# A change to a kernel

A Trainium2 kernel in raw Bass. Each change is traced through the code before it is run; then its result is given, and at the end why.

## The inputs

From the reference program:

~~~python
D_MODEL = 1024
BATCH = 1
SEQ = 256
DEPTH = 2
GRID_W = 64
CTX_LEN = 256
N_MOD = 9
D_FF = 2816
EPS = 1e-6
ROPE_BASE = 10000.0
RET_WIDTH = D_MODEL // 2
RET_HEADS = 4
RET_HEAD_DIM = RET_WIDTH // RET_HEADS
RET_CHUNK = 128
S5_WIDTH = D_MODEL - RET_WIDTH
S5_GROUP = 16
S5_GROUPS = S5_WIDTH // S5_GROUP
S5_STATE = 64
S5_DT_MIN = 0.001
S5_DT_MAX = 0.1
AB_IN_WIDTH = 4 * RET_WIDTH + S5_WIDTH
NA_HEADS = 16
NA_HEAD_DIM = D_MODEL // NA_HEADS
NA_KH_MAX = 8
NA_KW = 16
NA_QBLOCK_W = 16
NA_KSPAN_W = 2 * NA_KW
NEG_INF = -1e30
kernel_name = "hybrid_retention_s5_natten_macaron_dit"
~~~

The reference program's inputs, by name, type and shape:

~~~text
x: float32 [1, 256, 1024]
c: float32 [1, 1024]
ctx: float32 [1, 256, 1024]
c_ctx: float32 [1024]
w_mod: float32 [2, 1024, 9216]
b_mod: float32 [2, 9216]
norm_g: float32 [2, 3, 1024]
ffn_w1: float32 [2, 2, 1024, 5632]
ffn_w2: float32 [2, 2, 2816, 1024]
w_in_ab: float32 [1, 1024, 2560]
w_out_ab: float32 [1, 1024, 1024]
ret_decay_logit: float32 [1, 2, 4]
s5_lam_re: float32 [1, 2, 32, 64]
s5_lam_im: float32 [1, 2, 32, 64]
s5_log_dt: float32 [1, 2, 32]
s5_b_re: float32 [1, 2, 32, 64, 16]
s5_b_im: float32 [1, 2, 32, 64, 16]
s5_c_re: float32 [1, 2, 32, 16, 64]
s5_c_im: float32 [1, 2, 32, 16, 64]
s5_d: float32 [1, 512]
s5_glu_w: float32 [1, 512, 512]
s5_glu_b: float32 [1, 512]
na_w_qkv: float32 [1, 1024, 3072]
na_w_o: float32 [1, 1024, 1024]
na_rpb: float32 [1, 16, 15, 31]
final_g: float32 [1024]
~~~

## The kernel

This version passes the check below. Parts that the changes do not touch are left out, as marked.

~~~python
from contextlib import ExitStack
import numpy as np
import concourse.bass as bass
from concourse import mybir
F32 = mybir.dt.float32
F32R = mybir.dt.float32r
ALU = mybir.AluOpType
ACT = mybir.ActivationFunctionType
AX = mybir.AxisListType
P = 128
D = 1024
KT = D // P
NCTX = 256
NLAT = 256
T = NCTX + NLAT
# ... lines 16 to 35 left out
BASE, SIZE, ORDER = {}, {}, []
_n = 0
for _name, _count in SEGMENTS:
    BASE[_name], SIZE[_name] = _n, _count
    ORDER.append(_name)
    _n += _count
TILES = _n
MOD_BESIDE = {"ffn0.up0": (8, 2, 1, 5), "ffn0.down0": (18, 1, 0, 4), "ffn0.up1": (22, 2, 0, 5),
              "ffn1.up0": (32, 2, 1, 5), "ffn1.down0": (42, 1, 0, 4), "ffn1.up1": (46, 2, 0, 5),
              "ffn2.up0": (56, 2, 1, 5), "ffn2.down0": (66, 1, 0, 4), "ffn2.up1": (70, 2, 0, 1)}
MOD_LOADS = {}
_at = [0, 0]
for _name in ORDER:
    if _name in MOD_BESIDE:
        MOD_LOADS[_name] = tuple(_at)
# ... lines 51 to 56 stand in the diff
MAGIC = 1.5 * 2 ** 23
LN2_HI, LN2_LO = 0.693359375, -2.12194440e-4
TWO_PI = float(np.nextafter(np.float32(2 * np.pi), np.float32(0)))
# ... lines 60 to 91 left out
def weight_tiles(x):
    tiles = np.zeros((TILES, P, 2048), np.float32)
# ... lines 94 to 102 left out
    w_in = column_tiles(x["w_in_ab"][0], 256)
    put("s5_in", w_in[8:])
    put("ret_in", w_in[:8])
    put("glu", column_tiles(x["s5_glu_w"][0], 256))
    put("ab_out", column_tiles(x["w_out_ab"][0], 256))
    qkv = column_tiles(x["na_w_qkv"][0], 256)
    for n, segment in enumerate(("na_q", "na_k", "na_v")):
        put(segment, qkv[4 * n:4 * n + 4])
    put("na_out", column_tiles(x["na_w_o"][0], 256))
    return tiles
def laid_out(x):
    out = {"tiles": weight_tiles(x)}
    out["h"] = np.concatenate([x["ctx"][0], x["x"][0]]).T.reshape(KT, P, T).transpose(1, 0, 2)
    cond = np.stack([x["c_ctx"], x["c"][0]])
    out["cond"] = np.repeat(cond.reshape(1, 2 * D), P, 0)
    out["columns"] = np.concatenate(
# ... lines 119 to 124 stand in the diff
                      .reshape(KT, P, KT, 2 * P))
    def by_state(a):
        return a.reshape(2, 16, 2, 64).transpose(2, 3, 1, 0).reshape(P, 32)
    dt = np.repeat(x["s5_log_dt"][0][:, :, None], 64, 2)
    out["s5_rows"] = np.stack([by_state(a) for a in (x["s5_lam_re"][0], x["s5_lam_im"][0], dt)], 1).reshape(P, 96)
    skip = np.zeros((32, 16, 32), np.float32)
    skip[np.arange(32), :, np.arange(32)] = x["s5_d"][0].reshape(16, 32).T
    out["s5_skip"] = skip.reshape(32, 512)
    b = np.stack([x["s5_b_re"][0], x["s5_b_im"][0]]).reshape(2, 2, 16, 2, 64, 16)
    out["s5_b"] = b.transpose(3, 4, 0, 2, 1, 5).reshape(P, 1024)
    c = np.stack([x["s5_c_re"][0], x["s5_c_im"][0]]).reshape(2, 2, 16, 2, 16, 64)
    out["s5_c"] = c.transpose(3, 5, 0, 2, 1, 4).reshape(P, 1024)
    out["decay"] = np.repeat(x["ret_decay_logit"][0].reshape(1, 8), P, 0)
    p, hd, r, c = np.ogrid[0:P, 0:NH, 0:6, 0:GRID_W]
    at = hd * RELH * RELW + (5 - p // GRID_W + r) * RELW - 48 + p % GRID_W + c
    rpb = x["na_rpb"].reshape(-1)
# ... lines 141 to 146 stand in the diff
        def sbuf(name, shape, dt=F32, scope=ctx):
            return scope.enter_context(nc.sbuf_tensor(name, shape, dt))
        const = sbuf("const", [P, C_END])
# ... lines 150 to 159 left out
        w_raw = sbuf("w_raw", [P, 2, 2048])
        w_hi = sbuf("w_hi", [P, 2, 2048], F32R)
        w_lo = sbuf("w_lo", [P, 2, 2048], F32R)
# ... lines 163 to 171 left out
        sq = sbuf("sq", [P, 2, T])
        sq_acc = sbuf("sq_acc", [P, T])
        stat = sbuf("stat", [P, 2 * 2 * 2 * (P + 1)])
        scaled = sbuf("scaled", [P, 2, T])
        normed = sbuf("normed", [P, 2, T])
# ... lines 177 to 243 left out
        const_in, ident_in, columns_in, cond_in = sem("const_in"), sem("ident_in"), sem("columns_in"), sem("cond_in")
        set_done = sem("set_done")
        cond_ready = sem("cond_ready")
        w_in = [sem("w_in0"), sem("w_in1")]
        hi_ready, lo_ready = sem("hi_ready"), sem("lo_ready")
        pe_done = sem("pe_done")
        ps_free = [sem("ps_free0"), sem("ps_free1")]
        mod_in = [sem("mod_in0"), sem("mod_in1")]
        h_in = [sem(f"h_in{n}") for n in range(KT // 2)]
        start_in = [sem(f"start_in{n}") for n in range(KT)]
        start_even, start_hi, start_lo = sem("start_even"), sem("start_hi"), sem("start_lo")
        start_product, start_copied, start_turned = sem("start_product"), sem("start_copied"), sem("start_turned")
        start_gain = sem("start_gain")
        mod_summed, mod_ready = sem("mod_summed"), sem("mod_ready")
        sil_ready, g_split = sem("sil_ready"), sem("g_split")
        sq_ready, sq_summed = sem("sq_ready"), sem("sq_summed")
        total_ready, std_ready = sem("total_ready"), sem("std_ready")
        rstd_ready, rstd_spread = sem("rstd_ready"), sem("rstd_spread")
        scaled_ready, a_hi_ready = sem("scaled_ready"), sem("a_hi_ready")
        a_ready, gain_ready = sem("a_ready"), sem("gain_ready")
        half_done, h_half, sq_part, half_summed = sem("half_done"), sem("h_half"), sem("sq_part"), sem("half_summed")
        open_hi, open_lo = sem("open_hi"), sem("open_lo")
        g_hi_ready, normed_lat = sem("g_hi_ready"), sem("normed_lat")
        dve_chain = sem("dve_chain")
        final_ready = sem("final_ready")
        s5_sem = {n: sem("s5_" + n) for n in (
# ... lines 270 to 272 left out
        ret_sem = {n: sem("ret_" + n) for n in (
            "loads", "gam_in", "qk", "swapped", "rope", "gam", "exp1", "slope", "least", "cross", "exp2", "mask", "s", "p", "o",
            "osq", "kept", "gated", "sum", "std", "rstd", "spread", "mixed", "cast", "mix", "y_split", "ymix")}
        na_sem = {n: sem("na_" + n) for n in (
# ... lines 277 to 282 stand in the diff
        FFN_AT = [slice(t0, T) for t0 in FFN_T0[:3]] + [LAST_AT]
        NORM_T0 = (0, 0, 0, 0, 0, NCTX, NCTX)
        AFTER_NORM = ("ffn0.up0", "s5_in", "ffn1.up0", "ffn2.up0", "na_k", "ffn3.up0")
        def width(segment):
            if "down" in segment:
                return BLOCKS[int(segment[-1])] * P
            return 4 * 256 if segment == "glu" else 2048
        def g_base(segment):
            return 22 * int(segment[3]) + (BLOCKS[0] if segment.endswith("1") else 0)
        def segment_of(n):
            for s in ORDER:
                if BASE[s] <= n < BASE[s] + SIZE[s]:
# ... lines 295 to 326 left out
        prob = [scaled[:, 0], scaled[:, 1], normed[:, 0], normed[:, 1]]
        decay_of = [sq[:]] + [decay[:, n] for n in range(3)]
        cross_of = [prod[:, 0:512]] + [cross[:, n] for n in range(3)]
        ahead = [scaled[:, 0], scaled[:, 1], normed[:, 0], normed[:, 1]]
        hsq = [sq[:, 0], sq[:, 1], normed[:, 0], normed[:, 1]]
# ... lines 332 to 334 left out
        def early(value, n):
            return isinstance(value, int) and value < n
        def mod_at(segment, it, slot):
            first, per, begin, count = MOD_BESIDE.get(segment, (0, 0, 0, 0))
            if slot >= per or early(it, begin):
                return None
# ... lines 341 to 346 stand in the diff
            return j // 2, j % 2, 2 * (j % 2)
        def q_(name):
# ... lines 349 to 366 left out
        def mixer_loads(sp, segment):
            if segment == "ffn0.down0":
                sp.dma_start(pt[:, 0:3, :].rearrange("p a c -> p (a c)"), i["s5_rows"]).then_inc(s5_sem["rows"], 16)
                sp.dma_start(lgam, i["decay"]).then_inc(ret_sem["gam_in"], 16)
            if segment == "ret_in":
                sp.wait_ge(pe_done, BASE["s5_in"])
                sp.dma_start(lag[:], i["lags"]).then_inc(ret_sem["loads"], 16)
                sp.wait_ge(s5_sem["b"], 2)
                sp.dma_start(skip[:].rearrange("p q c -> p (q c)"), i["s5_skip"]).then_inc(s5_sem["skip"], 16)
            if segment == "ffn1.up0":
                sp.wait_ge(ret_sem["ymix"], 4)
                sp.dma_start(cond[:].rearrange("p v c -> p (v c)"), i["cond"]).then_inc(cond_in, 16)
            if segment in BIAS_BESIDE:
                sp.wait_ge(pe_done, BASE["na_k"])
                n = 8 * BIAS_BESIDE.index(segment)
                sp.dma_start(bias[:, n:n + 8].rearrange("p h r c -> p (h r c)"), i["na_bias"][:, n * 384:(n + 8) * 384]
                             ).then_inc(na_sem["bias"], 16)
        @block.sync
        def _(sp):
            def fetch_mod(segment, it, slot):
                u = mod_at(segment, it, slot)
                if u is None:
                    return
                per, begin = MOD_BESIDE[segment][1:3]
                sp.wait_ge(mod_ready, u if per == 1 or early(it, begin + 1) else u - 1)
                src = i["w_mod"][bass.ds(u, 1)].rearrange("a p c -> (a p) c")
                sp.dma_start(mod_raw[:, slot].rearrange("p a c -> p (a c)"), src).then_inc(mod_in[slot], 16)
            def fetch_weights(n, size, slot):
                if not early(n, 2):
# ... lines 396 to 404 stand in the diff
                        fetch_weights(n + 1, width(segment), 1 - slot)
# ... lines 406 to 411 stand in the diff
            sp.dma_start(columns[:], i["columns"]).then_inc(columns_in, 16)
            for n in range(KT // 2):
                sp.dma_start(h[:, 2 * n:2 * n + 2, :].rearrange("p k t -> p (k t)"),
                             i["h"][:, 2 * n:2 * n + 2, :].rearrange("p k t -> p (k t)")).then_inc(h_in[n], 16)
            sp.dma_start(const[:, C_IDENT:C_IDENT + P], i["const"][:, C_IDENT:C_IDENT + P]).then_inc(ident_in, 16)
# ... lines 417 to 422 left out
                fetch_start(m)
            sp.dma_start(const[:, P:C_END], i["const"][:, P:C_END]).then_inc(const_in, 16)
# ... lines 425 to 430 stand in the diff
                    sp.wait_ge(mod_ready, FIRST_UNITS)
                if segment == "ffn0.down1":
# ... lines 433 to 440 stand in the diff
            for k in range(KT):
                sp.wait_ge(final_ready, k + 1)
                sp.dma_start(out[k], out_t[:, k, :]).then_inc(out_stored, 16)
# ... lines 444 to 454 stand in the diff
                def finish(it, slot):
                    act.wait_ge(pe_done, BASE[segment] + 2 * it + slot + 1)
                    nc.scalar.activation(sil[:, slot, t0:T], ps[slot][:, 0, t0:T], ACT.Silu).then_inc(sil_ready, 1)
                    act.wait_ge(ps_free[slot], BASE[segment] // 2 + it + 1)
                    g = g_hi[:, bass.ds(2 * it + slot, 1), FFN_AT[int(segment[3])]].rearrange("p a t -> p (a t)")
                    nc.scalar.activation(g, gated[:, slot, t0:T], ACT.Copy).then_inc(g_hi_ready, 1)
                def body(it, last):
                    for slot in range(2):
# ... lines 463 to 468 stand in the diff
                    finish(0, 1)
# ... lines 470 to 476 stand in the diff
                t0 = NORM_T0[k_norm]
                per = 1 if "down" in last_h_tile(k_norm) else 2
# ... lines 479 to 484 left out
                nc.scalar.activation(sq[:, slot, t0:T], h[:, bass.ds(k, 1), t0:T].rearrange("p a t -> p (a t)"),
                                     ACT.Square).then_inc(sq_ready, 1)
            def down(segment):
                nxt = segment_of(BASE[segment] + SIZE[segment])
                k_norm = NORM_BESIDE.get(segment)
                tiles = SIZE[segment]
                def step(t, slot, first=False):
                    if segment == "ab_out" and t == 0:
                        pass
                    elif not (isinstance(t, int) and t == tiles - 1):
                        split_hi(BASE[segment] + t + 1, width(segment), 1 - slot)
                    elif nxt:
                        split_hi(BASE[segment] + t + 1, width(nxt), 0)
                    if k_norm and not first:
                        if "down" in segment:
                            square(k_norm, t - 1, 1 - slot)
                        else:
# ... lines 502 to 517 stand in the diff
                        prepare(0)
                else:
                    for t in range(tiles):
                        step(t, t % 2, t == 0)
            def halved_norm(k_norm):
                n = BASE[AFTER_NORM[k_norm]]
                last = range(norm_first(k_norm), KT)
                def square_half(k, half):
# ... lines 526 to 531 left out
                    ins = nc.scalar.activation(sq[:, k % 2, b:e], h[:, k, b:e], ACT.Square)
# ... lines 533 to 542 left out
                nc.scalar.activation(warm[:], eps[:], ACT.Sqrt)
                for k in last:
                    square_half(k, 0)
                root(0)
                for k in range(3):
                    high(k, 0)
                act.wait_ge(w_in[1], 8 * (n + 2))
                act.wait_ge(pe_done, n)
                nc.scalar.activation(w_hi[:, 1, 0:1024], w_raw[:, 1, 0:1024], ACT.Copy).then_inc(open_hi, 1)
                for k in last:
                    square_half(k, 1)
                high(3, 0)
                nc.scalar.activation(w_hi[:, 1, 1024:2048], w_raw[:, 1, 1024:2048], ACT.Copy).then_inc(hi_ready, 1)
# ... lines 556 to 577 left out
            def begin():
                def start_rows(m):
# ... lines 580 to 582 left out
                    nc.scalar.activation(start_row[:, m % 2, :], bank[m % 2][:, 0:2 * P], ACT.Copy).then_inc(start_copied, 1)
# ... lines 584 to 588 left out
                for n in range(KT // 2):
# ... lines 590 to 592 left out
                    nc.scalar.activation(scaled[:, n % 2, :], h[:, 2 * n, :], ACT.Square).then_inc(start_even, 1)
# ... lines 594 to 596 left out
                act.wait_ge(w_in[0], 16)
                nc.scalar.activation(w_hi[:, 0, 0:512], w_raw[:, 0, 0:512], ACT.Copy).then_inc(start_hi, 1)
                nc.scalar.activation(w_hi[:, 0, 512:2048], w_raw[:, 0, 512:2048], ACT.Copy).then_inc(hi_ready, 1)
# ... lines 600 to 627 left out
                    nc.scalar.activation(lg[2], lg[1], ACT.Ln, bias=ones[:, 0:1]).then_inc(ret_sem["exp1"], 1)
            def mixer0():
                S, R = s5_sem, ret_sem
# ... lines 631 to 638 stand in the diff
                            ins = nc.scalar.activation(
                                us[32 * s:32 * s + 32, 8 * j + q:8 * j + q + 5:4, :],
                                ps[j][32 * q:32 * q + 32, :, s::4], ACT.Copy)
                    ins.then_inc(S["us_act"], 1)
                def evacuate(j):
                    n = base + j
                    act.wait_ge(pe_done, n + 1)
                    p = ps[j % 2]
                    if j < 4:
                        nc.scalar.activation(qk[:, 2 * j:2 * j + 2, :], p[:, :, :], ACT.Copy).then_inc(R["qk"], 1)
                    elif j < 6:
                        nc.scalar.activation(vtok[:, :, (j - 4) * 256:(j - 3) * 256],
                                             p.rearrange("p a (b c) -> p (a b) c", b=2), ACT.Copy).then_inc(ps_free[j % 2], 1)
# ... lines 652 to 688 left out
                def turned(pair):
                    act.wait_ge(S["turned"], pair + 1)
                    nc.scalar.activation(vt[:, pair % 2].rearrange("p a b -> p (a b)"), bank[1 + pair % 2][:],
                                         ACT.Copy).then_inc(S["vt"], 1)
                def kernel_rows(pair):
# ... lines 694 to 697 left out
                    for s in range(4):
                        at = 224 * ql + 32 * (3 - s)
                        ins = nc.scalar.activation(kt[32 * s:32 * s + 32, b % 2, ql, :], ps_sum[0:32, at:at + P], ACT.Copy)
# ... lines 701 to 706 left out
                                                   bank[0][32 * t:32 * t + 32, q * P:(q + 1) * P], ACT.Gelu_apprx_tanh)
                    ins.then_inc(S["gelu"], 1)
                angles(0)
# ... lines 710 to 716 stand in the diff
                turned(1)
                def slopes(hd):
                    act.wait_ge(R["loads"], 16)
                    act.wait_ge(R["gam"], 2)
                    act.wait_ge(S["v" if hd == 0 else "y"], 16)
                    nc.scalar.activation(decay_of[hd][:, 0, :], lag[:], ACT.Copy, scale=lg[4][:, 4 + hd:5 + hd]).then_inc(R["slope"], 1)
# ... lines 723 to 728 left out
                def keep(hd):
                    act.wait_ge(R["o"], hd + 1)
                    nc.scalar.activation(hsq[hd], ps_sum[:], ACT.Square).then_inc(R["osq"], 1)
                    nc.scalar.activation(heads[:, hd, :], ps_sum[:], ACT.Copy).then_inc(R["kept"], 1)
                def sigmoids(j):
                    act.wait_ge(pe_done, BASE["glu"] + j + 1)
# ... lines 735 to 738 left out
                for b in range(8):
                    if b:
# ... lines 741 to 747 stand in the diff
                        turned(2 * b + 2)
                        turned(2 * b + 3)
# ... lines 750 to 780 left out
                for hd in range(4):
                    act.wait_ge(R["mixed"], hd + 1)
                    nc.scalar.activation(a_hi[:, 4 + hd, :], heads[:, hd, :], ACT.Copy).then_inc(R["cast"], 1)
                down("ab_out")
            def mixer1():
                N = na_sem
                norm(4)
                for segment in ("na_k", "na_q", "na_v"):
                    for j in range(4):
# ... lines 790 to 792 left out
                        act.wait_ge(pe_done, n + 1)
# ... lines 794 to 815 left out
                def copy_turned(j):
# ... lines 817 to 820 left out
                    nc.scalar.activation(prob_t[:, at:at + 2, :], ps[1][:, :, :], ACT.Copy).then_inc(N["copied"], 1)
                def high(tile):
                    act.wait_ge(N["o"], 4 * tile + 4)
                    nc.scalar.activation(
                        a_hi[:, tile, LAST_AT].rearrange("p (r c) -> p r c", c=GRID_W),
                        bank[tile % 2][:, 0:NLAT].rearrange("p (r c) -> p r c", c=GRID_W)[:, :, ::-1],
                        ACT.Copy).then_inc(N["hi"], 1)
# ... lines 828 to 849 left out
        def _(dve):
            chain = [0]
            def link(ins):
# ... lines 853 to 862 stand in the diff
                    c, v = n // 2, n % 2
                    if between and n == 2:
# ... lines 865 to 870 left out
                at = bass.ds(2 * u, 2)
# ... lines 872 to 882 left out
            def up(segment):
                t0 = FFN_T0[int(segment[3])]
                opens = segment in AFTER_NORM
# ... lines 886 to 889 left out
                def low(j, slot):
                    dve.wait_ge(g_hi_ready, g_base(segment) + j + 1)
                    hi, lo = [x[:, bass.ds(j, 1), FFN_AT[int(segment[3])]].rearrange("p a t -> p (a t)") for x in (g_hi, g_lo)]
                    nc.vector.tensor_tensor(lo, gated[:, slot, t0:T], hi.bitcast(F32), ALU.subtract).then_inc(g_split, 1)
                def body(it, last):
                    for slot in range(2):
                        nxt = width(segment) if not (last and slot) else width(segment_of(BASE[segment] + SIZE[segment]))
                        def between():
                            if not early(2 * it + slot, 1):
                                low(2 * it + slot - 1, 1 - slot)
# ... lines 900 to 905 stand in the diff
                    low(0, 0)
                    gating(0, 1)
                else:
# ... lines 909 to 915 stand in the diff
            def residual(n, slot, at, pair, t0, gated_by=gate):
                dve.wait_ge(pe_done, n + 1)
                for m in range(pair):
                    for half, b, e in halves(t0):
                        ins = nc.vector.scalar_tensor_tensor(
                            h[:, bass.ds(at + m, 1), b:e].rearrange("p a t -> p (a t)"),
                            ps[slot][:, m, b:e], gated_by[:, half, bass.ds(at + m, 1)],
                            h[:, bass.ds(at + m, 1), b:e].rearrange("p a t -> p (a t)"), ALU.mult, ALU.add)
                ins.then_inc(ps_free[slot], 1)
            def down(segment):
# ... lines 926 to 932 left out
                nxt = segment_of(BASE[segment] + SIZE[segment])
                def body(it, last):
                    for slot in range(2):
                        n = BASE[segment] + 2 * it + slot
                        def between():
                            if not (last and slot):
                                split_lo(n + 1, width(segment), 1 - slot)
                            elif nxt:
                                split_lo(n + 1, width(nxt), 1 - slot)
                        mod_beside(segment, it, slot, between)
                        if segment == "ffn0.down1" and 2 * it + slot < KT - 1:
                            prepare(2 * it + slot + 1)
                        if segment == "ffn0.down0" and last and slot:
# ... lines 946 to 951 stand in the diff
                else:
                    with dve.Fori(0, SIZE[segment] // 2 - 1) as it:
                        body(it, False)
                body(SIZE[segment] // 2 - 1, True)
            def halved_norm(k_norm):
# ... lines 957 to 965 left out
                def root_mean_half(half):
# ... lines 967 to 970 left out
                    parts = bank[half][:, 0:12].rearrange("p (n t) -> p t n", t=4)
# ... lines 972 to 975 left out
                def scale(k, half):
                    b, e = HALVES[half][1:]
                    if k >= 4:
                        dve.wait_ge(a_ready, made(k_norm, k - 4, half))
                    nc.vector.scalar_tensor_tensor(ahead[k % 4][:, b:e], h[:, k, b:e], gain[:, half, k:k + 1],
                                                   bank[half][:, b:e], ALU.mult, ALU.mult).then_inc(scaled_ready, 1)
                def low(k, half):
                    b, e = HALVES[half][1:]
                    dve.wait_ge(a_hi_ready, made(k_norm, k, half))
                    nc.vector.scalar_tensor_tensor(a_lo[:, k, b:e], ahead[k % 4][:, b:e],
                                                   modv[:, col(k_norm, 0) + k, half:half + 1],
                                                   a_hi[:, k, b:e].bitcast(F32), ALU.add, ALU.subtract).then_inc(a_ready, 1)
# ... lines 988 to 1002 left out
                dve.wait_ge(pe_done, n)
# ... lines 1004 to 1007 left out
                nc.vector.tensor_tensor(w_lo[:, 1, 0:1024], w_raw[:, 1, 0:1024], w_hi[:, 1, 0:1024].bitcast(F32),
                                        ALU.subtract).then_inc(open_lo, 1)
                low(3, 0)
                root_mean_half(1)
                dve.wait_ge(hi_ready, n + 2)
                nc.vector.tensor_tensor(w_lo[:, 1, 1024:2048], w_raw[:, 1, 1024:2048], w_hi[:, 1, 1024:2048].bitcast(F32),
                                        ALU.subtract).then_inc(lo_ready, 1)
# ... lines 1015 to 1021 left out
            def norm(k_norm):
# ... lines 1023 to 1034 left out
                def scale(k):
                    if k >= 4:
                        dve.wait_ge(a_ready, KT * PART_BASE[k_norm] + k - 3)
# ... lines 1038 to 1044 left out
                for k in range(KT):
                    dve.wait_ge(a_hi_ready, KT * PART_BASE[k_norm] + k + 1)
                    nc.vector.scalar_tensor_tensor(a_lo[:, k, LAST_AT], ahead[k % 4][:, NCTX:T],
                                                   modv[:, col(k_norm, 0) + k, 1:2],
                                                   a_hi[:, k, LAST_AT].bitcast(F32), ALU.add, ALU.subtract).then_inc(a_ready, 1)
# ... lines 1050 to 1053 left out
            def begin():
                def scale(k):
                    nc.vector.tensor_tensor(scaled[:, k % 2, :], h[:, k, :], ps_sum[:], ALU.mult).then_inc(scaled_ready, 1)
                for n in range(KT // 2):
# ... lines 1058 to 1062 left out
                    nc.vector.tensor_tensor(sq[:, n % 2, :], scaled[:, n % 2, :], normed[:, n % 2, :], ALU.add).then_inc(sq_ready, 2)
                root_mean(0)
                dve.wait_ge(start_hi, 1)
                nc.vector.tensor_tensor(w_lo[:, 0, 0:512], w_raw[:, 0, 0:512], w_hi[:, 0, 0:512].bitcast(F32),
                                        ALU.subtract).then_inc(start_lo, 1)
# ... lines 1068 to 1071 left out
                for k in range(KT):
# ... lines 1073 to 1084 left out
                    nc.vector.tensor_tensor(a_lo[:, k, :], normed[:, k % 2, :], a_hi[:, k, :].bitcast(F32),
                                            ALU.subtract).then_inc(a_ready, 1)
                    if k < KT - 2:
                        scale(k + 2)
                    if k == 0:
                        dve.wait_ge(hi_ready, 1)
                        nc.vector.tensor_tensor(w_lo[:, 0, 512:2048], w_raw[:, 0, 512:2048], w_hi[:, 0, 512:2048].bitcast(F32),
                                                ALU.subtract).then_inc(lo_ready, 1)
                    if k == 1:
                        split_lo(1, 2048, 1)
            def root_mean(k_norm):
                t0 = NORM_T0[k_norm]
                dve.wait_ge(sq_summed, KT * (k_norm + 1))
                parts = ps_sum[:, 0:4 * (3 if k_norm else KT // 2)].rearrange("p (n t) -> p t n", t=4)
                nc.vector.tensor_reduce(total[:, t0 // P:], parts[:, t0 // P:], AX.X, ALU.add).then_inc(total_ready, 1)
# ... lines 1100 to 1214 left out
            def mixer0():
                S, R = s5_sem, ret_sem
                mul, add, sub = ALU.mult, ALU.add, ALU.subtract
                base = BASE["ret_in"]
                norm(1)
                for j in range(2):
                    dve.wait_ge(pe_done, BASE["s5_in"] + j + 1)
# ... lines 1222 to 1229 stand in the diff
                    ins.then_inc(ps_free[j], 1)
                def build_w(b):
# ... lines 1232 to 1299 left out
                        nc.vector.tensor_tensor(x, x, p, add).then_inc(R["rope"] if m == 0 else ps_free[j % 2], 1)
                dve.wait_ge(S["pads"], 1)
# ... lines 1302 to 1315 stand in the diff
                        fraction(b + 1)
                        build_c(b + 1)
# ... lines 1318 to 1345 left out
                def y_mix(j):
                    dve.wait_ge(ps_free[j], (BASE["glu"] + j) // 2 + 1)
# ... lines 1348 to 1354 left out
                dve.wait_ge(pe_done, BASE["glu"])
# ... lines 1356 to 1378 left out
                dve.wait_ge(pe_done, BASE["glu"] + 2)
# ... lines 1380 to 1404 left out
            def mixer1():
# ... lines 1406 to 1426 left out
                def scale_probs(j):
# ... lines 1428 to 1431 left out
                    for n in range(2):
                        nc.vector.tensor_scalar(prob[at + n], prob[at + n], recip[:, 2 * j + n:2 * j + n + 1], None,
                                                ALU.mult).then_inc(N["scaled"], 1)
                def low(tile):
                    dve.wait_ge(N["hi"], tile + 1)
                    nc.vector.tensor_tensor(
# ... lines 1438 to 1440 left out
                        ALU.subtract).then_inc(N["mix"], 1)
# ... lines 1442 to 1474 left out
        def _(pool):
            def add_squares(k_norm):
                t0 = NORM_T0[k_norm]
                pool.wait_ge(sq_summed, KT * k_norm)
                for k in range(1, KT - 2):
# ... lines 1480 to 1482 left out
                    nc.gpsimd.tensor_tensor(sq_acc[:, t0:T], sq[:, 0, t0:T] if k == 1 else sq_acc[:, t0:T],
                                            sq[:, k % 2, t0:T], ALU.add).then_inc(sq_summed, 2 if k == 1 else 1)
            def mixer0():
# ... lines 1486 to 1490 left out
                pool.wait_ge(pe_done, BASE["s5_in"])
# ... lines 1492 to 1507 left out
        def _(pe):
# ... lines 1509 to 1516 left out
            def up(segment):
                t0 = FFN_T0[int(segment[3])]
                def body(it):
                    for slot in range(2):
                        pe.wait_ge(lo_ready, BASE[segment] + 2 * it + slot + 1)
                        pe.wait_ge(ps_free[slot], BASE[segment] // 2 + it)
                        w = [x[:, slot].rearrange("p (k h f) -> p k h f", k=KT, h=2) for x in (w_hi, w_lo)]
                        for k in range(KT):
                            for m in range(2):
                                mm = three(ps[slot][:, m, t0:T], [x[:, k, m] for x in w],
                                           (a_hi[:, k, FFN_AT[int(segment[3])]], a_lo[:, k, FFN_AT[int(segment[3])]]),
                                           k == 0, k == KT - 1)
                        mm.then_inc(pe_done, 1)
                opens = segment in AFTER_NORM
# ... lines 1531 to 1536 left out
            def down(segment):
# ... lines 1538 to 1540 left out
                def tile(it, slot):
                    pe.wait_ge(lo_ready, BASE[segment] + 2 * it + slot + 1)
# ... lines 1543 to 1550 left out
                    mm.then_inc(pe_done, 1)
                its = SIZE[segment] // 2
# ... lines 1553 to 1560 left out
            def close(k_norm, K, pair, weights, rows):
# ... lines 1562 to 1569 left out
                pe.wait_ge(lo_ready, n + 1)
# ... lines 1571 to 1586 left out
                if first == KT - 1:
                    half_sums(sq[:, 0], 1, 1).then_inc(sq_summed, 1)
                part(range(5, 6), 1)
                spread_half(k_norm, 0)
                part(range(6, K), 1).then_inc(pe_done, 1)
# ... lines 1592 to 1602 left out
            def halved_opening(k_norm):
                n = BASE[AFTER_NORM[k_norm]]
                def unit(slot, k, b, e, half):
# ... lines 1606 to 1608 left out
                    for m in range(2):
                        lo = (lambda: pe.wait_ge(a_ready, made(k_norm, k, half))) if slot == 0 and m == 0 else None
                        mm = three(ps[slot][:, m, b:e], [x[:, k, m] for x in w], (a_hi[:, k, b:e], a_lo[:, k, b:e]),
                                   k == 0 and half == 0, k == KT - 1, lo)
                    if k == KT - 1:
                        mm.then_inc(pe_done, 1)
                pe.wait_ge(lo_ready, n + 1)
# ... lines 1616 to 1619 left out
                for k in range(norm_first(k_norm), KT):
                    half_sums(sq[:, k % 2], k - KT + 3, 1).then_inc(sq_summed, 1)
# ... lines 1622 to 1631 left out
                for slot, k in ((0, 4), (0, 5), (0, 6), (0, 7), (1, 4), (1, 5), (1, 6), (1, 7)):
                    if (slot, k) == (1, 4):
                        pe.wait_ge(lo_ready, n + 2)
                    unit(slot, k, 0, T, 1)
            def norm(k_norm):
# ... lines 1637 to 1639 left out
                for k in (KT - 2, KT - 1):
                    pe.wait_ge(sq_ready, KT * k_norm + k + 1)
                    sums(sq[:, k % 2], k - KT + 3, t0).then_inc(sq_summed, 1)
# ... lines 1643 to 1647 left out
            def begin():
# ... lines 1649 to 1664 left out
                def first_products(slot, k):
                    if slot == 0:
                        if k == 0:
                            pe.wait_ge(start_lo, 1)
                        if k == 2:
                            pe.wait_ge(lo_ready, 1)
                        pe.wait_ge(a_hi_ready, k + 1)
                    elif k == 0:
                        pe.wait_ge(lo_ready, 2)
# ... lines 1674 to 1677 left out
                    if slot == 0:
                        pe.wait_ge(a_ready, k + 1)
                    for m in range(2):
                        mm = pe.matmul(ps[slot][:, m, :], w[0][:, k, m], a_lo[:, k, :], start=False, stop=(k == KT - 1))
                    if k == KT - 1:
                        mm.then_inc(pe_done, 1)
                pe.wait_ge(set_done, 6)
                pe.wait_ge(cond_ready, 1)
                for n in range(KT // 2):
                    pe.wait_ge(sq_ready, 2 * n + 2)
                    sums(sq[:, n % 2], n, 0).then_inc(sq_summed, 2)
# ... lines 1689 to 1710 left out
            def opening(k_norm):
# ... lines 1712 to 1715 left out
                for slot, k in order:
                    if k == 0:
                        pe.wait_ge(lo_ready, n + slot + 1)
# ... lines 1719 to 1722 left out
                    w = [x[:, slot].rearrange("p (k h f) -> p k h f", k=KT, h=2) for x in (w_hi, w_lo)]
                    for m in range(2):
                        lo = (lambda: pe.wait_ge(a_ready, KT * PART_BASE[k_norm] + k + 1)) if slot == 0 and m == 0 else None
                        mm = three(ps[slot][:, m, t0:T], [x[:, k, m] for x in w],
                                   (a_hi[:, k, LAST_AT], a_lo[:, k, LAST_AT]), k == 0, k == KT - 1, lo)
                    if k == KT - 1:
                        mm.then_inc(pe_done, 1)
            def mixer0():
# ... lines 1731 to 1733 left out
                    return x.rearrange("p n c -> p (n c)")
                def in_scan_order(x, d):
                    return x.rearrange("p (b j) -> p b j", b=2)[:, :, ::-1] if d else x
# ... lines 1737 to 1743 stand in the diff
                        for t in ((0, 1, 2), (3,))[part]:
                            o = ps[slot][:, t // 2, (t % 2) * 256:(t % 2) * 256 + 256]
# ... lines 1746 to 1748 left out
                    else:
                        w = [x[:, slot].rearrange("p (k m f) -> p k m f", k=KT, m=2) for x in (w_hi, w_lo)]
# ... lines 1751 to 1754 left out
                    if part == 1:
                        mm.then_inc(pe_done, 1)
# ... lines 1757 to 1851 left out
                def glu_tile(j):
                    n = BASE["glu"] + j
                    pe.wait_ge(lo_ready, n + 1)
# ... lines 1855 to 1859 left out
                    mm.then_inc(pe_done, 1)
                def out_tile(j, ks):
                    n = BASE["ab_out"] + j
                    pe.wait_ge(lo_ready, n + 1)
# ... lines 1864 to 1873 left out
                    if k == 3:
                        mm.then_inc(pe_done, 1)
                for b in range(8):
# ... lines 1877 to 1887 left out
                    else:
                        for n in (6, 7):
                            pe.wait_ge(ps_free[n % 2], (BASE["ret_in"] + n) // 2 + 1)
# ... lines 1891 to 1913 left out
                pe.wait_ge(ps_free[1], (BASE["glu"] + 1) // 2 + 1)
# ... lines 1915 to 1927 left out
            def pair_tile_from(segment, j):
                n, slot = BASE[segment] + j, j % 2
                pe.wait_ge(lo_ready, n + 1)
# ... lines 1931 to 1936 left out
                mm.then_inc(pe_done, 1)
            def pair_tile(segment, j, K, at, before=None, t0=0, rows=None):
                n, slot = BASE[segment] + j, j % 2
                pe.wait_ge(lo_ready, n + 1)
# ... lines 1941 to 1949 left out
                mm.then_inc(pe_done, 1)
            def value_tile(segment, j):
                n, slot = BASE[segment] + j, j % 2
                pe.wait_ge(lo_ready, n + 1)
# ... lines 1954 to 1960 left out
                mm.then_inc(pe_done, 1)
            def mixer1():
# ... lines 1963 to 1980 left out
                def turn_probs(j):
# ... lines 1982 to 1984 left out
                    for n in range(2):
                        pe.wait_ge(N["scaled"], 2 * j + n + 1)
# ... lines 1987 to 2042 left out
~~~

## The check

Each version is built for the chip and then run in the instruction-level simulator with its race detector on. The run must end, and the outputs must be finite and agree with the reference within bounds. A version can fail by a data race, a semaphore race, a deadlock, NaN or inf, wrong values, a read of memory that it has not written, or a refusal by the build. The simulator fills memory that was never written with NaN and refuses most reads of bytes that still belong to an earlier tile. The race detector takes semaphore waits and drains, with what follows from them, as order. Queue order serves between TensorE's matmuls and transposes, except in the row-tile case below; on another engine it does not order a compute instruction's write after an earlier compute instruction's read, whatever the distance. It also counts as data races, when nothing orders them, two engines on one PSUM bank and 32-partition quadrant, reads included; two matmuls from different row tiles of one tiling mode into one bank and quadrant; and two Pool instructions in which different Q7 cores both read or both write the same 16 partitions, the cores being counted from each operand's start partition. A wait on an engine's compute instruction covers its earlier compute instructions. Most reads of SBUF or PSUM bytes last written under another tensor's name are refused, padding included.

## Change 1, to the kernel above

~~~diff
--- before.py
+++ after.py
@@ -51,6 +51,7 @@
         for _slot in range(MOD_BESIDE[_name][1]):
             _at[_slot] += MOD_BESIDE[_name][3]
 BIAS_BESIDE = ("na_q", "na_v")
+PIECES = 16
 C_BIAS, C_GAIN, C_GLU, C_COND = 0, 2 * CHUNKS, 2 * CHUNKS + 56, 2 * CHUNKS + 60
 C_PICK = C_COND + 2 * KT
 COLUMNS = C_PICK + 2
@@ -119,6 +120,8 @@
         [by_partition(x["b_mod"]), by_partition(x["norm_g"]), by_partition(x["final_g"]), by_partition(x["s5_glu_b"]),
          cond.reshape(2, KT, P).transpose(2, 1, 0).reshape(P, 2 * KT),
          (np.arange(P)[:, None] % 32 == np.arange(2)).astype(np.float32)], 1)
+    out["split"] = (out["tiles"][BASE["ret_in"]:BASE["ret_in"] + 8].reshape(8, P, 2, 1024).transpose(0, 2, 1, 3)
+                    .reshape(PIECES, P, 1024))
     out["w_mod"] = (x["w_mod"].transpose(0, 2, 1).reshape(UNITS_MOD, 2, P, D).transpose(0, 2, 1, 3)
                     .reshape(UNITS_MOD, P, 2 * D))
     out["w_start"] = (x["w_mod"][0][:, 0:2 * D].reshape(KT, P, 2, KT, P).transpose(3, 1, 0, 2, 4)
@@ -141,6 +144,7 @@
     out["na_bias"] = rpb[np.clip(at, 0, rpb.size - 1)].reshape(P, NH * 6 * GRID_W)
     return {n: np.ascontiguousarray(a) for n, a in out.items()}
 def program(nc, i, out):
+    parts = nc.dram_tensor("parts", (PIECES, 2, P, 1024), F32, kind="Internal").ap()
     with ExitStack() as ctx:
         def sem(name):
             return ctx.enter_context(nc.semaphore(name))
@@ -277,6 +281,8 @@
             "bias", "masked", "s", "added", "max", "exp", "recip", "scaled", "turned", "copied", "o",
             "hi", "mix")}
         out_stored = sem("out_stored")
+        piece_in, piece_hi, piece_lo, piece_stored = sem("piece_in"), sem("piece_hi"), sem("piece_lo"), sem("piece_stored")
+        parts_in = [sem("parts_in0"), sem("parts_in1")]
         NORM_OF = (0, 2, 3, 5)
         FFN_T0 = (0, 0, 0, NCTX)
         LAST_AT = slice(112, 112 + NLAT)
@@ -341,6 +347,15 @@
             if begin + count < SIZE[segment] // 2 and not early(it, begin + count):
                 return None
             return first + per * (it - begin) + slot if begin else first + per * it + slot
+        def piece_at(segment, it, slot):
+            if segment == "ffn0.up0" and not early(it, 1):
+                return 2 * it + slot - 2
+            if segment == "ffn0.down0" and not (isinstance(it, int) and it == 3):
+                return 2 * it + slot + 10
+            return None
+        piece_raw = scaled[:].rearrange("p s t -> p (s t)")
+        piece_high = normed[:].rearrange("p s t -> p (s t)").bitcast(F32R)
+        piece_low = sq[:].rearrange("p s t -> p (s t)").bitcast(F32R)
         score_bank = [ps_all[:, 0:2, :], banks[:, 2:4, :]]
         PAIRS = UNITS // 2
         def pair_of(j):
@@ -396,9 +411,38 @@
                     sp.wait_ge(lo_ready, n - 1)
                 src = i["tiles"][bass.ds(n, 1), :, 0:size].rearrange("a p c -> (a p) c")
                 sp.dma_start(w_raw[:, slot, 0:size], src).then_inc(w_in[slot], 16)
+            def store_piece(p):
+                sp.wait_ge(piece_hi, p + 1)
+                sp.dma_start(parts[bass.ds(p, 1), 0].rearrange("a p c -> (a p) c"), piece_high.bitcast(F32)).then_inc(piece_stored, 16)
+                sp.wait_ge(piece_lo, p + 1)
+                sp.dma_start(parts[bass.ds(p, 1), 1].rearrange("a p c -> (a p) c"), piece_low.bitcast(F32)).then_inc(piece_stored, 16)
+            def load_piece(p):
+                if early(p, 1):
+                    sp.wait_ge(a_ready, KT)
+                src = i["split"][bass.ds(p, 1)].rearrange("a p c -> (a p) c")
+                sp.dma_start(piece_raw, src).then_inc(piece_in, 16)
+            def fetch_parts(j):
+                sp.wait_ge(pe_done, BASE["ret_in"] + j - 1)
+                sp.dma_start(w_hi[:, j % 2].bitcast(F32).rearrange("p (a c) -> p a c", a=2),
+                             parts[2 * j:2 * j + 2, 0].rearrange("a p c -> p a c")).then_inc(parts_in[j % 2], 16)
+                sp.dma_start(w_lo[:, j % 2].bitcast(F32).rearrange("p (a c) -> p a c", a=2),
+                             parts[2 * j:2 * j + 2, 1].rearrange("a p c -> p a c")).then_inc(w_in[j % 2], 16)
+            def retention_input():
+                for j in range(1, 8):
+                    fetch_parts(j)
+                    if j >= 6:
+                        sp.wait_ge(lo_ready, BASE["ret_in"])
+                        sp.dma_start(w_raw[:, j % 2, 0:width("glu")], i["tiles"][BASE["glu"] + j - 6, :, 0:width("glu")]
+                                     ).then_inc(w_in[j % 2], 16)
             def body(segment, it, last):
                 for slot in range(2):
                     n = BASE[segment] + 2 * it + slot
+                    if segment == "s5_in" and slot == 1:
+                        sp.wait_ge(piece_stored, 32 * PIECES)
+                        fetch_parts(0)
+                        continue
+                    if segment == "glu" and slot == 0:
+                        continue
                     if early(n, 1):
                         pass
                     elif not (last and slot):
@@ -406,6 +450,13 @@
                     elif segment_of(BASE[segment] + SIZE[segment]):
                         fetch_weights(n + 1, width(segment_of(BASE[segment] + SIZE[segment])), 0)
                     fetch_mod(segment, it, slot)
+                    p = piece_at(segment, it, slot)
+                    if p is not None:
+                        if not early(p, 1):
+                            store_piece(p - 1)
+                        load_piece(p)
+                    elif segment == "ffn0.down0" and slot == 0:
+                        store_piece(PIECES - 1)
             def fetch_start(m):
                 sp.dma_start(start_w[:, m].rearrange("p k c -> p (k c)"), i["w_start"][m].rearrange("p k c -> p (k c)")
                              ).then_inc(start_in[m], 16)
@@ -425,6 +476,9 @@
             sp.dma_start(cond[:].rearrange("p v c -> p (v c)"), i["cond"]).then_inc(cond_in, 16)
             for segment in ORDER:
                 mixer_loads(sp, segment)
+                if segment == "ret_in":
+                    retention_input()
+                    continue
                 its = SIZE[segment] // 2
                 body(segment, 0, its == 1)
                 if segment == "ffn0.up0":
@@ -433,8 +487,10 @@
                     sp.wait_ge(mod_ready, 32)
                     sp.dma_start(b_raw[:].rearrange("p n c k -> p (n c k)"), i["s5_b"]).then_inc(s5_sem["loads"], 16)
                     sp.dma_start(c_in[:].rearrange("p n c k -> p (n c k)"), i["s5_c"]).then_inc(s5_sem["loads"], 16)
+                if segment == "ffn0.up0":
+                    body(segment, 1, False)
                 if its > 2:
-                    with sp.Fori(1, its - 1) as it:
+                    with sp.Fori(2 if segment == "ffn0.up0" else 1, its - 1) as it:
                         body(segment, it, False)
                 if its > 1:
                     body(segment, its - 1, True)
@@ -444,11 +500,19 @@
             sp.wait_ge(out_stored, 16 * KT)
         @block.scalar
         def _(act):
-            def split_hi(n, size, slot):
+            def split_hi(n, size, slot, count=1):
                 act.wait_ge(w_in[slot], 8 * (n + 2 - slot))
                 if not early(n, 2):
                     act.wait_ge(pe_done, n - 1)
-                nc.scalar.activation(w_hi[:, slot, 0:size], w_raw[:, slot, 0:size], ACT.Copy).then_inc(hi_ready, 1)
+                nc.scalar.activation(w_hi[:, slot, 0:size], w_raw[:, slot, 0:size], ACT.Copy).then_inc(hi_ready, count)
+            def piece_to_high(p):
+                if p is not None:
+                    act.wait_ge(piece_in, 16 * (p + 1))
+                    if early(p, 1):
+                        act.wait_ge(a_ready, KT)
+                    else:
+                        act.wait_ge(piece_stored, 32 * p)
+                    nc.scalar.activation(piece_high, piece_raw, ACT.Copy).then_inc(piece_hi, 1)
             def up(segment):
                 t0 = FFN_T0[int(segment[3])]
                 opens = segment in AFTER_NORM
@@ -463,6 +527,7 @@
                         nxt = width(segment) if not (last and slot) else width(segment_of(BASE[segment] + SIZE[segment]))
                         split_hi(BASE[segment] + 2 * it + slot + 1, nxt, 1 - slot)
                         finish(it, slot)
+                        piece_to_high(piece_at(segment, it, slot))
                 if opens:
                     split_hi(BASE[segment] + 2, width(segment), 0)
                     finish(0, 0)
@@ -470,7 +535,9 @@
                     if segment in ("ffn0.up0", "ffn1.up0"):
                         act.wait_ge(cond_in, 16 if segment == "ffn0.up0" else 32)
                         nc.scalar.activation(cond[:], cond[:], ACT.Silu).then_inc(cond_ready, 1)
-                with act.Fori(1 if opens else 0, SIZE[segment] // 2 - 1) as it:
+                if segment == "ffn0.up0":
+                    body(1, False)
+                with act.Fori(2 if segment == "ffn0.up0" else 1 if opens else 0, SIZE[segment] // 2 - 1) as it:
                     body(it, False)
                 body(SIZE[segment] // 2 - 1, True)
             def square(k_norm, k, slot):
@@ -502,16 +569,19 @@
                             for m in range(2):
                                 square(k_norm, 2 * t - 2 + m, m)
                 if segment == "ffn0.down1":
+                    act.wait_ge(piece_stored, 32 * PIECES)
                     for t in range(tiles):
                         step(t, t % 2, t == 0)
                         if t < tiles - 1:
                             prepare(t + 1)
                 elif "down" in segment:
-                    step(0, 0, True)
-                    step(1, 1)
+                    for slot in range(2):
+                        step(slot, slot, slot == 0)
+                        piece_to_high(piece_at(segment, 0, slot))
                     with act.Fori(1, tiles // 2 - 1) as it:
                         for slot in range(2):
                             step(2 * it + slot, slot)
+                            piece_to_high(piece_at(segment, it, slot))
                     step(tiles - 2, 0)
                     step(tiles - 1, 1)
                     if segment == "ffn0.down0":
@@ -631,8 +701,6 @@
                 base = BASE["ret_in"]
                 norm(1)
                 for j in range(2):
-                    if j == 0:
-                        split_hi(BASE["ret_in"], 2048, 0)
                     act.wait_ge(pe_done, BASE["s5_in"] + j + 1)
                     for q in range(0, 2):
                         for s in range(4):
@@ -710,7 +778,6 @@
                 present_outputs(0)
                 scan_rates(0)
                 scan_rates(1)
-                split_hi(base + 1, 2048, 1)
                 sines(0)
                 evacuate(0)
                 turned(0)
@@ -741,7 +808,8 @@
                         gelu(2 * b - 1)
                     kernel_rows(2 * b)
                     kernel_rows(2 * b + 1)
-                    split_hi(base + b + 2, 2048 if b < 6 else width("glu"), b % 2)
+                    if b >= 6:
+                        split_hi(base + b + 2, width("glu"), b % 2, 9 if b == 6 else 1)
                     if b < 7:
                         angles(b + 1)
                         present_outputs(b + 1)
@@ -853,10 +921,16 @@
                 chain[0] += 1
                 ins.then_inc(dve_chain, 1)
                 dve.wait_ge(dve_chain, chain[0])
-            def split_lo(n, size, slot):
+            def split_lo(n, size, slot, count=1):
                 dve.wait_ge(hi_ready, n + 1)
                 nc.vector.tensor_tensor(w_lo[:, slot, 0:size], w_raw[:, slot, 0:size],
-                                        w_hi[:, slot, 0:size].bitcast(F32), ALU.subtract).then_inc(lo_ready, 1)
+                                        w_hi[:, slot, 0:size].bitcast(F32), ALU.subtract).then_inc(lo_ready, count)
+            def piece_to_low(p):
+                if p is not None:
+                    dve.wait_ge(piece_hi, p + 1)
+                    if not early(p, 1):
+                        dve.wait_ge(piece_stored, 32 * p)
+                    nc.vector.tensor_tensor(piece_low, piece_raw, piece_high.bitcast(F32), ALU.subtract).then_inc(piece_lo, 1)
             def mod_unit(u, raw, junk, acc, between=None):
                 done = 4 * (u - FIRST_UNITS)
                 for n in range(4):
@@ -900,6 +974,7 @@
                             split_lo(BASE[segment] + 2 * it + slot + 1, nxt, 1 - slot)
                         mod_beside(segment, it, slot, between)
                         gating(it, slot)
+                        piece_to_low(piece_at(segment, it, slot))
                 if opens:
                     split_lo(BASE[segment] + 2, width(segment), 0)
                     gating(0, 0)
@@ -909,7 +984,9 @@
                     body(0, False)
                 if segment in ("ffn0.up0", "ffn1.up0"):
                     dve.wait_ge(cond_ready, 2 if segment == "ffn0.up0" else 3)
-                with dve.Fori(1, SIZE[segment] // 2 - 1) as it:
+                if segment == "ffn0.up0":
+                    body(1, False)
+                with dve.Fori(2 if segment == "ffn0.up0" else 1, SIZE[segment] // 2 - 1) as it:
                     body(it, False)
                 body(SIZE[segment] // 2 - 1, True)
                 low(SIZE[segment] - 1, 1)
@@ -946,6 +1023,7 @@
                             prepare(0)
                         if not (last and slot and closing(segment)):
                             residual(n, slot, 2 * it + slot, 1, FFN_T0[f])
+                        piece_to_low(piece_at(segment, it, slot))
                 if segment == "ffn0.down1":
                     for it in range(SIZE[segment] // 2 - 1):
                         body(it, False)
@@ -1222,8 +1300,6 @@
                     for q in range(2, 4):
                         for s in range(4):
                             if q == 3 and s == 3:
-                                if j == 0:
-                                    split_lo(BASE["ret_in"], 2048, 0)
                                 dve.wait_ge(S["us_act"], j + 1)
                             ins = nc.vector.tensor_copy(us[32 * s:32 * s + 32, 8 * j + q:8 * j + q + 5:4, :],
                                                         ps[j][32 * q:32 * q + 32, :, s::4])
@@ -1302,14 +1378,13 @@
                 build_w(0)
                 fraction(0)
                 build_c(0)
-                split_lo(base + 1, 2048, 1)
                 for b in range(8):
                     rotate(2 * b)
                     turn_back(2 * b)
                     if b < 7:
                         build_w(b + 1)
-                    if b < 7:
-                        split_lo(base + b + 2, 2048 if b < 6 else width("glu"), b % 2)
+                    if b == 6:
+                        split_lo(base + 8, width("glu"), 0, 9)
                     rotate(2 * b + 1)
                     turn_back(2 * b + 1)
                     if b < 7:
@@ -1737,7 +1812,8 @@
                 def input_tile(j, part):
                     n, slot = BASE["ret_in"] + j, j % 2
                     if part == 0:
-                        pe.wait_ge(lo_ready, n + 1)
+                        pe.wait_ge(parts_in[slot], 16 * (j // 2 + 1))
+                        pe.wait_ge(w_in[slot], 8 * (n + 2 - slot))
                         pe.wait_ge(ps_free[slot], n // 2)
                     if j in (4, 5):
                         w = [x[:, slot].rearrange("p (k f) -> p k f", k=KT) for x in (w_hi, w_lo)]
~~~

### Trace

1. Hunks in order.
 - `PIECES = 16`; new input `split`; DRAM tensor `parts` [16, 2, 128, 1024]; semaphores `piece_in/hi/lo/stored` and `parts_in[2]`.
 - `piece_at`, plus views `piece_raw`=`scaled`, `piece_high`=`normed`, `piece_low`=`sq`.
 - SP: `store_piece`, `load_piece`, `fetch_parts`, `retention_input`. Skips are added in `body`, and `ffn0.up0` trip 1 is unrolled.
 - ACT: `split_hi` gains `count`; `piece_to_high` is added; the `ret_in` splits go away; a wait on `piece_stored` is added before `ffn0.down1`.
 - DVE: the same for `split_lo` and `piece_to_low`.
 - PE: `input_tile` waits on `parts_in` and `w_in` instead of `lo_ready`.

2. Sizes. `MOD_BESIDE` and g_base's 22 blocks fit up0 = 12 tiles, down0 = 8, up1 = 10, down1 = 8. That gives s5_in = 38, ret_in = 40..47, glu = 48, 49. The MOD count of 5 with begin 1 fits 6 trips of up0.

3. Does `piece_at` cover 16 pieces? up0 trips 1..5 give `2 * it + slot - 2` = 0..9. down0 trips 0..2 give `2 * it + slot + 10` = 10..15. Trip 3 gives None, and there SP runs `store_piece(PIECES - 1)` at slot 0. Coverage is complete. The unrolled trip 1 makes p = 0 an integer, so `early(p, 1)` works.

4. Layout. `reshape(8, P, 2, 1024).transpose(0, 2, 1, 3)` puts tile j's halves in pieces 2j and 2j+1. `parts[2 * j:2 * j + 2, 0]`, rearranged to "p a c", restores the 2048 columns. The values match.

5. Is `piece_raw` overwritten while still in use? SP runs `store_piece(p - 1)` before `load_piece(p)`, and it waits for `piece_hi` p and `piece_lo` p. Both readers are finished by then. For p = 0, `sp.wait_ge(a_ready, KT)` follows the last a_lo of `begin`, which consumed `normed`, itself derived from `scaled`.

6. Can `piece_high` or `piece_low` be overwritten before they are stored? ACT waits `piece_stored, 32 * p`. At that point only stores 0..p-1 have been issued, two of 16 each, so 32p is the complete total. The hi store of piece p comes after `piece_hi` p+1, hence after ACT's wait. DVE's wait at 32p, placed behind `piece_hi` p+1, is already met. No partial count can satisfy either one early.

7. Does the unrolled trip 1 change `fetch_mod`? With `it` = 1 an integer, `early(it, begin + 1)` is now true, so u = 9 waits for `mod_ready` 9 rather than 8. Unit 8 runs beside slot 0, whose weights and mod data SP has already fetched, so SP waits longer without a cycle. Trip 0 of `ffn0.up1` uses the same branch.

8. Piece deadlock: SP at one slot waits for piece p-1, which ACT and DVE finish at the end of the preceding slot. The weights and mod data of that slot were issued earlier. ACT's wait for `32 * PIECES` before down1 needs only SP's trip 3 of down0. No cycle is found. The buffers that `mod_beside` and `prepare` use are left out.

9. Slot reuse in `fetch_parts(j)`: `pe_done` >= 39 + j covers tile 38 + j, the previous tenant of slot j % 2. For j = 0 this is s5_in tile 38 and for j = 1 it is tile 39. DVE's reads of `w_hi` for those tiles precede `lo_ready`, which precedes the end of PE's work on them. The reuse is ordered.

10. Operand rules: the SP DMAs into and out of `parts` use `.bitcast(F32)` on the SBUF side, and `parts` is F32, so they do not cast. `piece_high` and `piece_low` are written as F32R by ACT and DVE, so the stored bits are rounded. Whether the builder objects to a DMA producer for an F32R matmul operand is not stated by the Trainium skill.

11. hi/lo counts: after tile 39 both stand at 40. The glu split adds 9, giving 49; `split_lo(base + 8, ..., 9)` waits `hi_ready` 49 and brings `lo_ready` to 49. The later ab_out fetch, n = 50, waits `lo_ready` 49. These agree.

12. `w_in` totals. PE waits `w_in[slot], 8 * (n + 2 - slot)`. For j = 0, n = 40, the value is 336 = 21 loads; slot 0 has 20 loads (0..38 even), and the w_lo load of parts 0 is the 21st. For j = 6, n = 46, it is 384 = 24 loads; for glu, n = 48, ACT waits 400 = 25 loads. As final totals these are right.

13. Which increments can meet each of those waits? For j = 2 the w_lo DMA is issued after `pe_done` 41, so tile 40 has been consumed and its DMA has landed. Only one `w_in[0]` DMA is then outstanding, and the wait is unambiguous. The middle trips through j = 5 behave the same way.

14. For j = 6, `fetch_parts(6)` issues the w_lo load with `.then_inc(parts_in[...])` for hi and `w_in[0]` for lo. Then come `sp.wait_ge(lo_ready, BASE["ret_in"])`, which asks for 40, and the glu DMA into `w_raw[:, 0, ...]`, which also increments `w_in[0]`. Does `lo_ready` 40 hold SP until the w_lo load lands? It was reached when tile 39 was split, before `pe_done` 40, and SP has already passed `pe_done` 45. The wait closes nothing.

15. So two DMAs on `w_in[0]` are in flight from 368. PE's wait for 384 can be met by the glu DMA's 16, or by a mixture such as 8 + 8, while w_lo of tile 46 has not landed. The Trainium skill's DMA page says exactly this: two DMAs in flight sharing one semaphore can pass a wait before the earlier one has landed, and DMAs from one issuing engine do not complete in FIFO order. `parts_in[0]` covers the w_hi DMA only, a separate transfer, so it does not order w_lo.

16. j = 7 repeats it: parts 7's w_lo and glu tile 1 both go to `w_in[1]`, with PE waiting for 384. In the former code `fetch_weights` waited `lo_ready` n - 1, so the prior load of that slot had been consumed before the next increment could start. The new path lacks that for these two loads.

17. Remaining: ACT's glu `split_hi` waits for 400, the full total, and `pe_done` 47, so its writes of `w_hi[0]` come after tile 46. `piece_stored` at `32 * PIECES` is also a full total.

18. Weighing: the piece pipeline and the counts hold. The fault that stands is the shared `w_in[slot]` for w_lo parts 6 and 7 and the glu loads: no printed line orders the second increment after PE's wait. It is a semaphore race on every run, with a possible early read of `w_lo` as its consequence. The forecast is a semaphore race.

Verdict before the run: it fails with a semaphore race (chance of passing: 10 in 100).

### Result

The version failed with a semaphore race.

~~~text
SemaphoreRace: PE (I-8407) waits for semaphore $106 w_in0 >= 384, which can be met by SP (I-414) (incremented it to 384) and also by SP (I-416) (incremented it to 400): on hardware the wait may pass after either.
~~~

## Trying a fix

Step 15 found this fault: I-414 is likely the `w_lo` load of `fetch_parts(6)` and I-416 the first `glu` load, both on `w_in0`. Step 16's twin on `w_in1` needs the same cure: SP must see 384 before issuing each `glu` load.

~~~diff
--- before.py
+++ after.py
@@ -433,4 +433,5 @@
                     if j >= 6:
                         sp.wait_ge(lo_ready, BASE["ret_in"])
+                        sp.wait_ge(w_in[j % 2], 8 * (BASE["ret_in"] + j + 2 - j % 2))
                         sp.dma_start(w_raw[:, j % 2, 0:width("glu")], i["tiles"][BASE["glu"] + j - 6, :, 0:width("glu")]
                                      ).then_inc(w_in[j % 2], 16)
~~~

For j = 6 and j = 7 the new wait asks for 384, the full total before the `glu` load of that slot. The later increments are then ordered after the ones that PE counts, so PE's wait has one meaning. No deadlock follows, since the awaited DMA has already been issued. The remaining risk is a data race that this message hid, in left-out users of `scaled`, `normed` or `sq`. Chance of passing: 77 in 100.

The patched version passed the check.

The run confirms that SP's wait for 384, placed before each `glu` load, removes the ambiguity, and it reported no data race on `scaled`, `normed` or `sq`; the patched version was not run on a chip. The patch cures the fault. It gives up an overlap: the `glu` loads, and `fetch_parts(7)` behind the first, now start only after the `w_lo` load before them has landed.

## Why change 1 failed

An increment that a wait did not count is safe when it is ordered after the wait or after the increments that the wait counted; the `glu` load was ordered after neither. The Trainium skill's DMA page gives the ground: two DMAs in flight on one semaphore can pass a wait before the earlier has landed. Before the change, `lo_ready` n - 1 in `fetch_weights` protected these loads. A chip could therefore multiply with a stale `w_lo` of tile 46 (not run).

The trace in hindsight. The forecast was right. Steps 14 and 15 decided it. The larger total in the message is both loads on top of 368, which agrees with steps 12 and 17. Step 16's slot 1 case recounts the same way for n = 47, but the message names only `w_in0`; its twin was not run by itself, and the patched version guards both slots. Step 10's open doubt is settled for the check only as to DMAs from `parts`, an Internal tensor: the patched version still fills F32R operands by these DMAs through `.bitcast(F32)`. It also keeps the piece pipeline and the 9-step counts of steps 3 to 8 and 11. Step 2's segment bases were inferred from printed constants; step 8 left buffers unseen.

To carry over. When a second DMA is put on a semaphore that is waited on by running total, check that it cannot be issued before the earlier wait has passed or the increments it counts have arrived. A guard that an earlier wait already implies adds no order.
